# A change to a kernel

A Trainium2 kernel in Tile. Each change is traced through the code before it is run; then its result is given, and at the end why.

## The inputs

From the reference program:

~~~python
D_MODEL = 1024
BATCH = 1
SEQ = 1024
DEPTH = 1
DEC_BATCH = 8
DEC_SEQ = 4
PAST_LEN = 1024
PAGE_SIZE = 128
D_CONV = D_MODEL
CONV_WIDTH = 3
HEAD_DIM = 64
HEADS_PER_GROUP = 8
DILATED_GROUPS = ((128, 1), (512, 4), (2048, 16))
N_GROUPS = 3
D_ATT = HEADS_PER_GROUP * HEAD_DIM
D_QKV = N_GROUPS * D_ATT
D_FF = 4 * D_MODEL
N_BUCKETS = 32
MAX_DISTANCE = 2048
BLOCK = 128
N_MOD = 6
RMS_EPS = 1e-6
ATT_SCALE = HEAD_DIM ** -0.5
PROJ_SIZES = (D_CONV, D_CONV, D_CONV, D_QKV, D_QKV, D_QKV, D_MODEL, D_MODEL)
D_PROJ = 3 * D_CONV + 3 * D_QKV + 2 * D_MODEL
kernel_name = "gated_conv_dilated_swa_hybrid_step"
_drawn_inputs = setup_inputs
def setup_inputs(seed: int = 0) -> dict:
    key = jax.random.key(seed)
    ks = jax.random.split(key, 32)
    f32 = jnp.float32
    def nrm(k, shape, scale=1.0):
        return jax.random.normal(k, shape, f32) * scale
    wb = [min(w, PAST_LEN) for (w, _) in DILATED_GROUPS]
    kv = lambda kk, n: nrm(kk, (DEPTH, DEC_BATCH, n, HEADS_PER_GROUP, HEAD_DIM))
    return {
        "x_prompt": nrm(ks[0], (BATCH, SEQ, D_MODEL)),
        "x_sample": nrm(ks[1], (DEC_BATCH, DEC_SEQ, D_MODEL)),
        "c_prompt": nrm(ks[2], (BATCH, D_MODEL)),
        "c_sample": nrm(ks[3], (DEC_BATCH, D_MODEL)),
        "state_conv": nrm(ks[4], (DEPTH, DEC_BATCH, CONV_WIDTH - 1, D_CONV)),
        "cache_k1": kv(ks[5], wb[0]),
        "cache_v1": kv(ks[6], wb[0]),
        "cache_k2": kv(ks[7], wb[1]),
        "cache_v2": kv(ks[8], wb[1]),
        "cache_k3": kv(ks[9], wb[2]),
        "cache_v3": kv(ks[10], wb[2]),
        "rel_bias": nrm(ks[11], (N_BUCKETS, N_GROUPS * HEADS_PER_GROUP), 0.5),
        "norm1_g": 1.0 + nrm(ks[12], (DEPTH, D_MODEL), 0.02),
        "norm2_g": 1.0 + nrm(ks[13], (DEPTH, D_MODEL), 0.02),
        "w_ada": nrm(ks[14], (DEPTH, D_MODEL, N_MOD * D_MODEL), 0.5 * D_MODEL ** -0.5),
        "b_ada": nrm(ks[15], (DEPTH, N_MOD * D_MODEL), 0.02),
        "w_in": nrm(ks[16], (DEPTH, D_MODEL, D_PROJ), D_MODEL ** -0.5),
        "conv_w": nrm(ks[17], (DEPTH, CONV_WIDTH, D_CONV), CONV_WIDTH ** -0.5),
        "q_norm_g": 1.0 + nrm(ks[18], (DEPTH, HEAD_DIM), 0.02),
        "k_norm_g": 1.0 + nrm(ks[19], (DEPTH, HEAD_DIM), 0.02),
        "w_conv_out": nrm(ks[20], (DEPTH, D_CONV, D_MODEL), D_CONV ** -0.5),
        "w_attn_out": nrm(ks[21], (DEPTH, D_ATT, D_MODEL), D_ATT ** -0.5),
        "w_o": nrm(ks[22], (DEPTH, D_MODEL, D_MODEL), D_MODEL ** -0.5),
        "w_mlp_in": nrm(ks[23], (DEPTH, D_MODEL, D_FF), D_MODEL ** -0.5),
        "w_mlp_out": nrm(ks[24], (DEPTH, D_FF, D_MODEL), D_FF ** -0.5),
    }
def setup_inputs(seed=0):
    import zlib
    import numpy as np
    out = dict(_drawn_inputs(seed))
    spreads = {}
    factors = {'rel_bias': 5.202, 'norm2_g': 6.183, 'q_norm_g': 26.903, 'k_norm_g': 7.802}
    for name, (base, spread) in spreads.items():
        noise = np.random.default_rng([zlib.crc32(name.encode()), seed]).standard_normal(out[name].shape)
        drawn = base * np.exp(spread * noise) if base else spread * noise
        out[name] = __import__('jax').numpy.asarray(drawn.astype(out[name].dtype))
    for name, factor in factors.items():
        out[name] = (out[name] * factor).astype(out[name].dtype)
    return out
~~~

## The kernel

This version passes the check below. Parts that the changes do not touch are left out, as marked.

~~~python
from collections import deque
from contextlib import ExitStack
import numpy as np
import concourse.bass as bass
import concourse.tile as tile
from concourse import mybir
F32 = mybir.dt.float32
F32R = mybir.dt.float32r
AF = mybir.ActivationFunctionType
ALU = mybir.AluOpType
AX = mybir.AxisListType
PSUM = bass.MemoryType.PSUM
DRAM = bass.MemoryType.DRAM
P = 128
T = 1056
NP = 1024
CH = 352
NCH = 3
KD = 8
NPC2 = NP - 2 * CH
NB = 8
NT = 4
HD = 64
EPS = 1e-6
NEG = -1.0e30
LOW = -3.0e38
RW = 383
DIL = (1, 4, 16)
NBLK = 8
class Trunk:
    def __init__(self, ctx, tc, t):
# ... lines 32 to 35 left out
        self.ck = pool(name="chunks", bufs=8)
        self.wp = pool(name="weights", bufs=3)
        self.sm = pool(name="small", bufs=3)
# ... lines 39 to 44 stand in the diff
        self.act_load = 0.0
        self.dve_load = 0.0
    def page(self, name, shape=(P, T), dt=F32):
        return self.pg.tile(list(shape), dt, name=name, tag="pg")
# ... lines 49 to 54 stand in the diff
        n = 1
        for d in in_.shape[1:]:
            n *= d
        a, d = 0.2 + n / 1120.0, 0.12 + n / 960.0
        if self.act_load + a <= self.dve_load + d:
            self.act_load += a
            self.nc.scalar.copy(out, in_)
# ... lines 62 to 64 left out
    def slot(self):
        due = [f for n, f in self.later if n <= 1]
# ... lines 67 to 78 stand in the diff
            self.later = [(n - 1, f) for n, f in self.later if n > 1]
            for f in due:
                f()
    def flush_bg(self):
        while self.bg:
            for _ in self.bg.popleft():
                pass
    def split(self, hi, lo, src, n, hi_on="act", lo_on="dve"):
        nc = self.nc
        if hi_on == "act":
            nc.scalar.copy(hi, src)
        else:
            nc.vector.tensor_copy(hi, src)
        eng = nc.vector if lo_on == "dve" else nc.gpsimd
        eng.tensor_tensor(out=lo, in0=src, in1=hi.bitcast(F32), op=ALU.subtract)
    def plan_weights(self, srcs):
        self.srcs = srcs
        self.raw, self.wt = {}, {}
        self.nload = self.nprep = 0
    def load_to(self, i):
        while self.nload <= min(i, len(self.srcs) - 1):
            w = self.wp.tile([P, 1024], F32, name="wraw", tag="wraw", bufs=2)
            self.nc.sync.dma_start(out=w, in_=self.srcs[self.nload])
            self.raw[self.nload] = w
            self.nload += 1
    def prep_to(self, i):
        while self.nprep <= min(i, len(self.srcs) - 1):
            self.load_to(self.nprep)
            w = self.raw.pop(self.nprep)
            hi = self.wp.tile([P, 1024], F32R, name="whi", tag="whi", bufs=3)
            lo = self.wp.tile([P, 1024], F32R, name="wlo", tag="wlo", bufs=3)
            for s in (slice(0, 512), slice(512, 1024)):
                self.split(hi[:, s], lo[:, s], w[:, s], 512)
            self.wt[self.nprep] = (hi, lo)
            self.nprep += 1
            self.load_to(self.nprep + 1)
    def gemm(self, ps, w, blocks, ops):
        hi, lo = w
        seq = []
        for b, (xh, xl) in zip(blocks, ops):
            s = slice(b * P, (b + 1) * P)
            seq += [(hi[:, s], xh), (hi[:, s], xl), (lo[:, s], xh)]
        n = len(seq)
        for i, (a, x) in enumerate(seq):
# ... lines 123 to 129 stand in the diff
    def neg_rstd(self, out, ss, tmp, r0, eps_ap, eps):
        nc = self.nc
        nc.scalar.activation(tmp, ss, AF.Ln, bias=eps_ap)
        nc.scalar.activation(r0, tmp, AF.Exp, scale=-0.5)
        nc.scalar.activation(tmp, r0, AF.Square, scale=float(0.5 ** 0.5))
        nc.vector.scalar_tensor_tensor(out=tmp, in0=ss, scalar=eps, in1=tmp, op0=ALU.add, op1=ALU.mult)
        nc.vector.scalar_tensor_tensor(out=out, in0=tmp, scalar=1.5, in1=r0, op0=ALU.subtract, op1=ALU.mult)
# ... lines 137 to 234 stand in the diff
        for c in range(4):
            j = r * 16 + c * 4
# ... lines 237 to 243 stand in the diff
        nc.sync.dma_start(out=rel, in_=t["rel_bias"])
        self.z = [self.dp.tile([8, P * RW], F32, name=f"z{g}") for g in range(3)]
# ... lines 246 to 248 left out
        for g in range(3):
            oh = self.page("oh", (32, 384))
            nc.sync.dma_start(out=oh, in_=t["row_onehot"][g])
            ps = self.bank("o")
# ... lines 253 to 257 left out
        for g in range(3):
            src = rows[g]
# ... lines 260 to 263 left out
    def load_bias(self, g, j):
        nc = self.nc
        z = self.z[g]
        W = 256 if g < 2 else 128
        b = self.sm.tile([P, 2, 256], F32, name="bias", tag="bias", bufs=2)
        if g < 2:
            for hh in range(2):
                o = (2 * j + hh) * P * RW + 127
                nc.sync.dma_start(out=b[:, hh, :], in_=bass.AP(tensor=z.tensor, offset=z.offset + o, ap=[[RW - 1, P], [1, 256]]))
        else:
            nc.gpsimd.memset(b[:, :, 0:W], NEG)
            for hh in range(2):
                for q in range(2):
                    o = (2 * j + hh) * P * RW + 255
                    nc.sync.dma_start(out=b[64 * q:64 * q + 64, hh, 64 * q:64 * q + 64],
                                      in_=bass.AP(tensor=z.tensor, offset=z.offset + o, ap=[[RW - 1, 64], [1, 64]]))
        return b
    def perm(self, page, g, c):
# ... lines 282 to 286 left out
        L = NP // d
        a0 = n0 // d
        return page[:, 0:NP].rearrange("p (r a) -> p r a", r=d)[:, :, a0:a0 + n // d], d
    def put(self, page, g, c, fn):
        n = NPC2 if c == 2 else CH
        dst, d = self.perm(page, g, c)
        if d is None:
            fn(dst, slice(0, n), None)
        else:
            fn(dst, slice(0, n), d)
        if c == 2:
# ... lines 298 to 335 stand in the diff
                    in_=page[:, 0:NP].rearrange("p (r a) -> p r a", r=4)[:, :, P:2 * P])
                self.nc.sync.dma_start(out=o[j, :, 512:544], in_=page[:, NP:T])
            elif g == 0:
                self.nc.sync.dma_start(out=o[j], in_=page[:, NP - P:T])
            else:
                self.nc.sync.dma_start(out=o[j], in_=page)
        self.later.append((3, f))
    def v_epilogue(self, g, j, c, ps, st):
        if c == 0:
            st["v"] = self.page("v")
        def cp(dst, s, d):
            a = ps[:, s]
            if d is not None:
                a = a.rearrange("p (a r) -> p r a", r=d)
# ... lines 350 to 356 stand in the diff
        self.evac(st["h"][:, c * CH:(c + 1) * CH], ps[:, :CH])
    def conv_c(self, m, c, ps, st):
        nc = self.nc
        n = NPC2 if c == 2 else CH
        if c == 0:
            st["u"] = self.page("u", (P, NP + 2))
            st["us"] = self.sm.tile([P, NB, 6], F32, name="us", tag="us", bufs=2)
# ... lines 364 to 366 left out
        nc.vector.tensor_tensor(out=u[:, 2 + c * CH:2 + c * CH + n], in0=ps[:, :n], in1=h[:, c * CH:c * CH + n], op=ALU.mult)
# ... lines 368 to 383 left out
    def conv_b(self, m, c, ps, st):
# ... lines 385 to 389 left out
    def gate(self, i, c, ps, st):
        if c == 0:
            st["g"] = self.page("graw")
        gp = st["g"]
        self.evac(gp[:, c * CH:(c + 1) * CH], ps[:, :CH])
        if c == 2:
            self.later.append((3, lambda: self.nc.sync.dma_start(out=self.gate_d[i], in_=gp)))
    def attn_tiles(self, g):
        if g < 2:
            d = DIL[g]
            L = NP // d
            out = []
            for r in range(d):
                for q in range(L // P):
                    q0 = r * L + q * P
                    if q == 0:
                        out.append((q0, q0, 1, P, r, q))
                    else:
                        out.append((q0, q0 - P, 2, 0, r, q))
            return out
# ... lines 410 to 415 stand in the diff
            b = self.bank("o")
            for i in range(4):
                nc.tensor.transpose(b[:, i * P:(i + 1) * P], v[:, (4 * h + i) * P:(4 * h + i + 1) * P], self.ident)
            self.evac(vt[:, 4 * h:4 * h + 4, :], b.rearrange("p (i f) -> p i f", i=4))
            yield 450
        b = self.bank("o")
        nc.tensor.transpose(b[0:32, 0:P], v[:, NP:T], self.ident)
        self.evac(self.vnew[32 * g:32 * g + 32, j * P:(j + 1) * P], b[0:32, 0:P])
        yield 100
        tiles = self.attn_tiles(g)
        n = len(tiles)
        st = {}
        for i in range(n + 2):
            if i < n:
                self.att_scores(tiles[i], q, k, bias, st, i)
                yield 340.0 * 2
            if i >= 2:
                self.att_pv(tiles[i - 2], g, j, vt, st, i - 2)
                yield 430.0 * tiles[i - 2][2]
            if 1 <= i <= n:
                self.att_tr(tiles[i - 1], st, i - 1)
                yield 220.0 * tiles[i - 1][2]
    def att_scores(self, tl, q, k, bias, st, i):
        nc = self.nc
        q0, k0, nk, b0, _, _ = tl
        N = nk * P
        ps = [self.bank("s") for _ in range(2)]
        S = self.page("S", (P, 1024))
        ot = self.sm.tile([P, 2, 66], F32, name="ot", tag="ot", bufs=3)
        ng = self.sm.tile([P, 2], F32, name="ng", tag="ng", bufs=3)
        for x, (a, b) in enumerate((("hi", "hi"), ("hi", "lo"), ("lo", "hi"))):
            for hh in range(2):
                pr = slice(64 * hh, 64 * hh + 64)
                nc.tensor.matmul(ps[hh][:, :N], q[a][pr, q0:q0 + P], k[b][pr, k0:k0 + N], start=(x == 0), stop=(x == 2))
        for hh in range(2):
            nc.vector.tensor_tensor_reduce(
                out=S[:, hh * 256:hh * 256 + N], in0=ps[hh][:, :N], in1=bias[:, hh, b0:b0 + N],
                scale=1.0, scalar=LOW, op0=ALU.add, op1=ALU.max, accum_out=ot[:, hh, 64:65])
        nc.vector.tensor_scalar(ng, ot[:, :, 64], -1.0, None, op0=ALU.mult)
        for hh in range(2):
            s = S[:, hh * 256:hh * 256 + N]
            nc.scalar.activation(s, s, AF.Exp, bias=ng[:, hh:hh + 1], accum_out=ot[:, hh, 65:66])
        st[i] = (S, ot)
    def att_tr(self, tl, st, i):
        nk = tl[2]
        S, ot = st[i]
        ps = self.bank("pt")
        for hh in range(2):
            for kt in range(nk):
                c = hh * nk + kt
                self.nc.tensor.transpose(
                    ps[:, c * P:(c + 1) * P], S[:, hh * 256 + kt * P:hh * 256 + (kt + 1) * P], self.ident)
        self.evac(S[:, 512:512 + 2 * nk * P], ps[:, 0:2 * nk * P])
    def att_pv(self, tl, g, j, vt, st, i):
        nc = self.nc
        q0, k0, nk, _, r, qt = tl
        S, ot = st.pop(i)
        ps = self.bank("o")
        for hh in range(2):
            for kt in range(nk):
                c = hh * nk + kt
                nc.tensor.matmul(
                    ps[:, hh * HD:(hh + 1) * HD], S[:, 512 + c * P:512 + (c + 1) * P],
                    vt[:, k0 // P + kt, hh * HD:(hh + 1) * HD], start=(kt == 0), stop=(kt == nk - 1))
        self.evac(ot[:, :, 0:HD], ps[:, 0:P].rearrange("p (h d) -> p h d", h=2))
        o = self.o_d[g]
        cols = slice(2 * j * 66, (2 * j + 2) * 66)
        if g == 0:
            dst = o[q0:q0 + P, cols]
        elif g == 1:
            dst = o.rearrange("(a r) f -> r a f", r=4)[r, qt * P:(qt + 1) * P, cols]
        else:
            dst = o.rearrange("(a r) f -> r a f", r=16)[2 * r:2 * r + 2, :, cols]
        of = ot.rearrange("p h f -> p (h f)")
# ... lines 490 to 494 left out
    def decode(self):
        nc, t = self.nc, self.t
        qs, ks = self.samp
# ... lines 498 to 521 left out
        def take(n, ahead):
            while len(loaded) < min(n + ahead, len(plan)):
                shape, src = plan[len(loaded)]
# ... lines 525 to 547 left out
        ps = self.bank("pt")
# ... lines 549 to 551 left out
        ps = self.bank("pt")
# ... lines 553 to 561 left out
        for Q in range(2):
# ... lines 563 to 565 left out
            S = self.page("Sd", (P, 992))
# ... lines 567 to 597 left out
            pt = self.page("ptd", (P, 8, P))
# ... lines 599 to 641 left out
    def merge(self):
# ... lines 643 to 656 left out
        for p in range(4):
# ... lines 658 to 672 left out
            acc = self.page("oacc", (P, 16, HD))
# ... lines 674 to 691 left out
    def run(self):
        nc, t, c = self.nc, self.t, self.cp
        self.samp = [c.tile([P, 12, 32], F32, name=f"samp{i}") for i in range(2)]
# ... lines 695 to 700 left out
        units = [(g, j) for j in range(4) for g in range(3)]
# ... lines 702 to 705 left out
        jobs = []
# ... lines 707 to 713 left out
        for jb in jobs:
# ... lines 715 to 722 left out
        srcs += [t["w_o"][i] for _ in range(NCH) for i in range(8)]
# ... lines 724 to 727 left out
        for b in range(NBLK):
            if b + 1 < NBLK:
                ml.append(("i", b + 1, 0))
            ml += [("o", b, x) for x in range(4)]
            if b + 1 < NBLK:
                ml += [("i", b + 1, x) for x in range(1, 4)]
# ... lines 734 to 779 stand in the diff
        self.flush_bg()
        self.nc.sync.dma_start(out=t["u_out"], in_=self.uo)
        ybh, ybl = [], []
        def conv_yb(k):
# ... lines 784 to 786 left out
            ybh.append(h)
            ybl.append(l)
            def f():
                for ch in range(NCH):
# ... lines 791 to 801 left out
        for i in range(4):
            for x in range(2):
# ... lines 804 to 808 left out
                ma.append(o)
                for ch in range(NCH):
                    s = slice(ch * CH, (ch + 1) * CH)
                    ps = self.bank("g")
                    self.gemm(ps[:, :CH], self.wt[base + i], range(4 * x, 4 * x + 4),
                              [(self.oh[j][:, s], self.ol[j][:, s]) for j in range(4)])
# ... lines 815 to 820 stand in the diff
        sgs = {0: sig(0)}
        self.flush_later()
        mixh, mixl = {}, {}
        for ch in range(NCH):
            for a in range(3):
                n = min(3, KD - 3 * a)
# ... lines 827 to 830 left out
        for m in range(8):
            if m < 7:
                sgs[m + 1] = sig(m + 1)
            for ch in range(NCH):
                s = slice(ch * CH, (ch + 1) * CH)
                ps = self.bank("g")
                self.gemm(ps[:, :CH], self.wt[base + m], range(KD), [(ybh[k][:, s], ybl[k][:, s]) for k in range(KD)])
                y = self.chunk("mx")
                nc.vector.tensor_tensor(out=y, in0=ps[:, :CH], in1=sgs[m][:, s], op=ALU.mult)
                nc.vector.tensor_tensor(out=y, in0=y, in1=ma[m][:, s], op=ALU.add)
# ... lines 841 to 846 stand in the diff
        base += 8
        del ybh, ybl
        copies = self.cache_copies()
        x1 = []
        for k in range(KD):
            x = self.page("x1")
            nc.sync.dma_start(out=x, in_=t["xT"][:, k, :])
            x1.append(x)
        self.mul2 = c.tile([P, KD, 9], F32, name="mul2")
        self.mod_mul(self.mul2, 32, self.g2)
        add2 = self.modT[:, 24:32, :]
# ... lines 858 to 863 stand in the diff
            ss = ssb[:, :CH]
            for m in range(8):
                i = base + ch * 8 + m
                self.prep_to(i + 1)
                ps = self.bank("g")
                self.gemm(ps[:, :CH], self.wt.pop(i), range(KD), [(mixh[k, ch], mixl[k, ch]) for k in range(KD)])
                self.residual(x1[m], ps, gate1, m, ch)
                sq, sqh, sql = self.chunk("sq"), self.chunk("sqh", dt=F32R), self.chunk("sql", dt=F32R)
                nc.scalar.activation(sq, x1[m][:, s], AF.Square)
                self.split(sqh, sql, sq, CH, hi_on="dve", lo_on="pool")
# ... lines 874 to 880 stand in the diff
                    i = ch * KD + k
                    if i % 3 == 0:
# ... lines 883 to 895 stand in the diff
            hh, hl = hid[m]
            for ch in chs:
                s = slice(ch * CH, (ch + 1) * CH)
                ps = self.bank("g")
                self.gemm(ps[:, :CH], self.wt[i], range(KD), [(x2h[k, ch], x2l[k, ch]) for k in range(KD)])
                y = self.chunk("rl")
                nc.scalar.activation(y, ps[:, :CH], AF.Relu)
# ... lines 903 to 909 stand in the diff
            for y in range(2):
                m = 2 * x + y
                for ch in range(NCH):
                    s = slice(ch * CH, (ch + 1) * CH)
                    ps = self.bank("g")
                    self.gemm(ps[:, :CH], self.wt[i], range(4 * y, 4 * y + 4),
                              [(hid[b * 4 + k][0][:, s], hid[b * 4 + k][1][:, s]) for k in range(4)])
# ... lines 917 to 934 stand in the diff
            if kd == "i":
                mlp_in(base + i, b, x, [0, 1, 2])
            else:
                mlp_out(base + i, b, x)
        for _ in copies:
            pass
    def residual(self, x, ps, gate, m, c):
        nc = self.nc
        n = NPC2 if c == 2 else CH
        s = slice(c * CH, c * CH + n)
        nc.vector.scalar_tensor_tensor(out=x[:, s], in0=ps[:, :n], scalar=gate[:, m, 0:1], in1=x[:, s],
                                       op0=ALU.mult, op1=ALU.add)
        if c == 2:
            tmp = self.sm.tile([P, NB, NT], F32, name="rs", tag="rs", bufs=2)
# ... lines 949 to 964 left out
def _constants():
    f = np.float32
    c = {"ident": np.eye(P, dtype=f)}
    blk = np.zeros((P, P), f)
# ... lines 969 to 987 left out
    for tt in range(NT):
# ... lines 989 to 1037 left out
def _layout(i):
# ... lines 1039 to 1047 left out
    vec = np.zeros((P, 128), f)
# ... lines 1049 to 1052 left out
    vec[:, 88] = np.tile(i["q_norm_g"].reshape(HD), 2)
    vec[:, 89] = np.tile(i["k_norm_g"].reshape(HD), 2)
# ... lines 1055 to 1075 left out
    return {k: np.ascontiguousarray(d[k]) for k, _ in _IN}
def _results(r):
    y = r["yT"].transpose(1, 0, 2).reshape(1024, T).T
    yp, ys = y[:NP].reshape(1, NP, 1024), y[NP:].reshape(NB, NT, 1024)
    u = r["u_out"].transpose(1, 0, 2).reshape(1024, 18)
    p_conv = u[:, 0:2].T.reshape(1, 1, 2, 1024)
    s_conv = u[:, 2:].reshape(1024, NB, 2).transpose(1, 2, 0).reshape(1, NB, 2, 1024)
    pk, sk = [], []
    for g, d in enumerate(DIL):
        for n in ("k", "v"):
# ... lines 1086 to 1092 stand in the diff
            c = r[f"s{n}{g + 1}"]
            if n == "k":
                c = c.transpose(0, 3, 2, 1).reshape(NB, -1, 512)
            if g == 1 and n == "k":
                c = c.reshape(NB, 4, 128, 512).transpose(0, 2, 1, 3)
            if g == 2:
                c = c.reshape(NB, 16, 64, 512).transpose(0, 2, 1, 3)
            c = c.reshape(NB, -1, 512)
            if g < 2:
                c = c[:, NT:]
# ... lines 1103 to 1128 left out
~~~

## The check

Each version is built for the chip and then run in the instruction-level simulator with its race detector on. The run must end, and the outputs must be finite and agree with the reference within bounds. A version can fail by a data race, a semaphore race, a deadlock, NaN or inf, wrong values, a read of memory that it has not written, or a refusal by the build. The simulator fills memory that was never written with NaN and refuses most reads of bytes that still belong to an earlier tile. Tile gives a tile its slot at its first write; tiles of one tag take their slots in the order in which the code first writes them, while other ready work may be reordered; a deadlock over slots is found when the kernel is built.

## Change 1, to the kernel above

~~~diff
--- before.py
+++ after.py
@@ -39,6 +39,8 @@
         self.pp = pool(name="psum", bufs=1, space=PSUM)
         self.dp = pool(name="scratch", bufs=1, space=DRAM)
         self.bg = deque()
+        self.paced = deque()
+        self.pause = 0
         self.credit = 0.0
         self.rate = 0.0
         self.later = []
@@ -49,6 +51,7 @@
     def chunk(self, name, shape=(P, CH), dt=F32):
         return self.ck.tile(list(shape), dt, name=name, tag="ck")
     def bank(self, tag):
+        tag = {"ada": "s"}.get(tag, tag)
         bufs = {"g": 3, "s": 2}.get(tag, 1)
         return self.pp.tile([P, 512], F32, name="ps_" + tag, tag="ps_" + tag, bufs=bufs)
     def evac(self, out, in_):
@@ -67,12 +70,21 @@
         self.later = [(n - 1, f) for n, f in self.later if n > 1]
         for f in due:
             f()
-        self.credit = min(self.credit + self.rate, 4 * self.rate)
+        self.credit = min(self.credit + self.rate, 2 * self.rate) if self.bg else 0.0
         while self.bg and self.credit > 0:
             try:
-                self.credit -= next(self.bg[0])
+                cost = next(self.bg[0])
+                if cost is None:
+                    break
+                self.credit -= cost
             except StopIteration:
                 self.bg.popleft()
+        self.pause -= 1
+        while self.paced and self.pause <= 0:
+            try:
+                self.pause += next(self.paced[0])
+            except StopIteration:
+                self.paced.popleft()
     def flush_later(self):
         while self.later:
             due = [f for n, f in self.later if n <= 1]
@@ -123,7 +135,6 @@
             if i == n // 2 and n > 12:
                 self.slot()
             self.nc.tensor.matmul(ps, a, x, start=(i == 0), stop=(i == n - 1))
-        self.slot()
     def sumsq_mm(self, ss, ones, sqh, sql, start, stop):
         self.nc.tensor.matmul(ss, ones, sqh, start=start, stop=False)
         self.nc.tensor.matmul(ss, ones, sql, start=False, stop=stop)
@@ -137,98 +148,134 @@
     def modulate(self, k, c, src, r, mul_t, add_t, hi, lo):
         nc = self.nc
         y = self.chunk("y_mod")
-        nc.vector.tensor_tensor(out=y, in0=src, in1=r, op=ALU.mult)
+        if r is not None:
+            nc.vector.tensor_tensor(out=y, in0=src, in1=r, op=ALU.mult)
+            src = y
         n = NPC2 if c == 2 else CH
-        nc.vector.tensor_scalar(y[:, :n], y[:, :n], mul_t[:, k, 0:1], add_t[:, k, 0:1], op0=ALU.mult, op1=ALU.add)
+        if k % 2:
+            nc.scalar.activation(y[:, :n], src[:, :n], AF.Identity, bias=add_t[:, k, 0:1], scale=mul_t[:, k, 0:1])
+        else:
+            nc.vector.tensor_scalar(y[:, :n], src[:, :n], mul_t[:, k, 0:1], add_t[:, k, 0:1], op0=ALU.mult, op1=ALU.add)
         if c == 2:
-            v = y[:, n:CH].rearrange("p (b t) -> p b t", t=NT)
-            for tt, op in ((mul_t, ALU.mult), (add_t, ALU.add)):
+            v, w = (a[:, n:CH].rearrange("p (b t) -> p b t", t=NT) for a in (y, src))
+            for a, tt, op in ((w, mul_t, ALU.mult), (v, add_t, ALU.add)):
                 nc.vector.tensor_tensor(
-                    out=v, in0=v, in1=tt[:, k, 1:9].unsqueeze(2).to_broadcast([P, NB, NT]), op=op)
-        self.split(hi, lo, y, CH, lo_on="pool")
+                    out=v, in0=a, in1=tt[:, k, 1:9].unsqueeze(2).to_broadcast([P, NB, NT]), op=op)
+        self.split(hi, lo, y, CH, lo_on="pool" if k % 2 else "dve")
     def start(self):
         nc, t = self.nc, self.t
         c = self.cp
         self.cT = c.tile([P, KD, 32], F32, name="cT")
         nc.sync.dma_start(out=self.cT, in_=t["cT"])
-        xp = []
-        for k in range(KD):
-            x = self.page("x")
-            nc.sync.dma_start(out=x, in_=t["xT"][:, k, :])
-            xp.append(x)
+        xp = [self.page("x") for _ in range(KD)]
+        def load_x(ch):
+            s = slice(ch * CH, (ch + 1) * CH)
+            for k in range(KD):
+                nc.sync.dma_start(out=xp[k][:, s], in_=t["xT"][:, k, s])
+        load_x(0)
+        self.load_to(0)
         self.ident = c.tile([P, P], F32, name="ident")
         nc.scalar.dma_start(out=self.ident, in_=t["ident"])
         blk = c.tile([P, P], F32, name="blk")
         nc.scalar.dma_start(out=blk, in_=t["blk"])
         vec = c.tile([P, 128], F32, name="vec")
         nc.scalar.dma_start(out=vec, in_=t["vec"])
+        load_x(1)
+        wada = self.ada_loads(0, range(KD))
+        load_x(2)
+        self.load_to(1)
         self.b_ada, self.g1, self.g2 = vec[:, 0:48], vec[:, 48:56], vec[:, 56:64]
         self.cw = vec[:, 64:88].rearrange("p (a k) -> p a k", a=3)
-        self.qkg = c.tile([P, 2], F32, name="qkg")
-        nc.vector.tensor_scalar(self.qkg[:, 0:1], vec[:, 88:89], -1.0, None, op0=ALU.mult)
-        nc.vector.tensor_scalar(self.qkg[:, 1:2], vec[:, 89:90], -8.0, None, op0=ALU.mult)
         eps = c.tile([P, 2], F32, name="eps")
         nc.vector.memset(eps[:, 0:1], 1024 * EPS)
         nc.vector.memset(eps[:, 1:2], 64 * EPS)
         self.eps = eps
-        self.blk_r = c.tile([P, P], F32R, name="blk_r")
-        nc.vector.tensor_copy(self.blk_r, blk)
-        nc.vector.memset(blk, 1.0)
         self.ones_r = c.tile([P, P], F32R, name="ones_r")
-        nc.vector.tensor_copy(self.ones_r, blk)
+        one = self.page("one", (P, P))
+        nc.vector.memset(one, 1.0)
+        nc.vector.tensor_copy(self.ones_r, one)
         sig = self.chunk("sig", (P, KD * 32))
         cflat = self.cT.rearrange("p a b -> p (a b)")
         nc.scalar.activation(sig, cflat, AF.Sigmoid)
         nc.vector.tensor_tensor(out=cflat, in0=cflat, in1=sig, op=ALU.mult)
         nc.scalar.preload_act_table_set("natural_log_exp_and_others")
+        self.blk_r = c.tile([P, P], F32R, name="blk_r")
+        nc.vector.tensor_copy(self.blk_r, blk)
+        self.qkg = c.tile([P, 2], F32, name="qkg")
+        nc.vector.tensor_scalar(self.qkg[:, 0:1], vec[:, 88:89], -1.0, None, op0=ALU.mult)
+        nc.vector.tensor_scalar(self.qkg[:, 1:2], vec[:, 89:90], -8.0, None, op0=ALU.mult)
         self.modT = c.tile([P, 48, 9], F32, name="modT")
-        for _ in self.ada(0):
+        self.mul1 = c.tile([P, KD, 9], F32, name="mul1")
+        def stats(ch):
+            s = slice(ch * CH, (ch + 1) * CH)
+            ss = self.bank("ss")[:, :CH]
+            for k in range(KD):
+                sq = self.chunk("sq")
+                nc.scalar.activation(sq, xp[k][:, s], AF.Square)
+                nc.tensor.matmul(ss, one, sq, start=(k == 0), stop=(k == KD - 1))
+                if k % 2:
+                    yield 300
+            tmp, r0, r = self.chunk("ln"), self.chunk("r0"), self.chunk("r")
+            self.neg_rstd(r, ss, tmp, r0, eps[:, 0:1], 1024 * EPS)
+            yield 300
+            for k in range(KD):
+                nc.vector.tensor_tensor(out=xp[k][:, s], in0=xp[k][:, s], in1=r, op=ALU.mult)
+                if k % 2:
+                    yield 300
+        def apply(ch):
+            s = slice(ch * CH, (ch + 1) * CH)
+            for k in range(KD):
+                self.modulate(k, ch, xp[k][:, s], None, self.mul1, self.add1, self.xh[k][:, s], self.xl[k][:, s])
+                if k % 2:
+                    yield 300
+        def rest():
+            self.load_to(2)
+            yield from apply(1)
+            yield from stats(2)
+            yield from apply(2)
+        for ch in range(2):
+            for _ in stats(ch):
+                pass
+        self.prep_to(0)
+        for _ in self.ada(0, wada):
             pass
-        ss = [self.bank("g") for _ in range(NCH)]
-        for k in range(KD):
-            for ch in range(NCH):
-                s = slice(ch * CH, (ch + 1) * CH)
-                sq, sqh, sql = self.chunk("sq"), self.chunk("sqh", dt=F32R), self.chunk("sql", dt=F32R)
-                nc.scalar.activation(sq, xp[k][:, s], AF.Square)
-                self.split(sqh, sql, sq, CH, hi_on="dve", lo_on="pool")
-                self.sumsq_mm(ss[ch][:, :CH], self.ones_r, sqh, sql, k == 0, k == KD - 1)
-        self.mul1 = c.tile([P, KD, 9], F32, name="mul1")
         self.mod_mul(self.mul1, 8, self.g1)
         self.add1 = self.modT[:, 0:8, :]
         self.xh = [self.page("xh", dt=F32R) for _ in range(KD)]
         self.xl = [self.page("xl", dt=F32R) for _ in range(KD)]
-        for ch in range(NCH):
-            s = slice(ch * CH, (ch + 1) * CH)
-            tmp, r0, r = self.chunk("ln"), self.chunk("r0"), self.chunk("r")
-            self.neg_rstd(r, ss[ch][:, :CH], tmp, r0, eps[:, 0:1], 1024 * EPS)
-            for k in range(KD):
-                self.modulate(k, ch, xp[k][:, s], r, self.mul1, self.add1, self.xh[k][:, s], self.xl[k][:, s])
+        for _ in apply(0):
+            pass
+        self.bg.append(rest())
     def mod_mul(self, out, t0, g):
         nc = self.nc
         nc.vector.tensor_scalar(out, self.modT[:, t0:t0 + 8, :], -32.0, -32.0, op0=ALU.mult, op1=ALU.add)
         nc.vector.tensor_tensor(out=out, in0=out, in1=g.unsqueeze(2).to_broadcast([P, KD, 9]), op=ALU.mult)
-    def ada(self, r):
-        nc = self.nc
-        acc = self.bank("pt")
-        for k0 in range(0, KD, 4):
-            ws = {}
-            for k in range(k0, k0 + 4):
-                for h in range(2):
-                    w = self.page("wada", (P, 1024))
-                    nc.sync.dma_start(
-                        out=w, in_=self.t["w_ada"][k * P:(k + 1) * P, r * 2048 + h * 1024:r * 2048 + (h + 1) * 1024])
-                    ws[k, h] = w
-            yield 3000
-            for k in range(k0, k0 + 4):
-                for c in range(4):
-                    nc.tensor.matmul(
-                        acc[32 * c:32 * c + 32, :], self.cT[:, k, :], ws[k, c // 2][:, (c % 2) * 512:(c % 2 + 1) * 512],
-                        start=(k == 0), stop=(k == KD - 1), tile_position=(0, 32 * c))
-                yield 1000
+    def ada_loads(self, r, ks):
+        ws = {}
+        for k in ks:
+            for h in range(2):
+                w = self.page("wada", (P, 1024))
+                self.nc.sync.dma_start(
+                    out=w, in_=self.t["w_ada"][k * P:(k + 1) * P, r * 2048 + h * 1024:r * 2048 + (h + 1) * 1024])
+                ws[k, h] = w
+        return ws
+    def ada(self, r, ws=None):
+        nc = self.nc
+        acc = self.bank("ada")
+        for k in range(KD):
+            if r and k % 4 == 0:
+                ws = self.ada_loads(r, range(k, k + 4))
+                yield 8
+            for c in range(4):
+                nc.tensor.matmul(
+                    acc[32 * c:32 * c + 32, :], self.cT[:, k, :], ws[k, c // 2][:, (c % 2) * 512:(c % 2 + 1) * 512],
+                    start=(k == 0), stop=(k == KD - 1), tile_position=(0, 32 * c))
+            if k % 4 == 3:
+                yield 1
         m = self.page("ada_m", (P, 512))
         nc.vector.tensor_copy(m, acc)
-        tr = self.bank("o")
-        yield 1500
+        tr = self.bank("pt")
+        yield 1
         for b in range(4):
             nc.tensor.transpose(tr[:, b * P:(b + 1) * P], m[:, b * P:(b + 1) * P], self.ident)
         v = tr.rearrange("p (b c x) -> p c b x", b=4, x=32)
@@ -237,7 +284,7 @@
             nc.vector.tensor_tensor(
                 out=self.modT[:, j:j + 4, :], in0=v[:, c, :, 0:9],
                 in1=self.b_ada[:, j:j + 4].unsqueeze(2).to_broadcast([P, 4, 9]), op=ALU.add)
-        yield 500
+        yield 1
     def bias_rows(self):
         nc, t = self.nc, self.t
         rel = self.sm.tile([32, 24], F32, name="rel", tag="rel", bufs=1)
@@ -298,38 +345,38 @@
             fn(page[:, NP:T], slice(n, CH), None)
     def qk_epilogue(self, is_k, g, j, c, ps, st):
         nc = self.nc
+        if c == 0:
+            st["n"] = self.page("kn" if is_k else "qn")
+        qn = st["n"]
+        qc = qn[:, c * CH:(c + 1) * CH]
         sq, sqh, sql = self.chunk("sq"), self.chunk("sqh", dt=F32R), self.chunk("sql", dt=F32R)
         nc.scalar.activation(sq, ps[:, :CH], AF.Square)
-        self.split(sqh, sql, sq, CH, hi_on="dve", lo_on="pool")
-        if c == 0:
-            st["qn"] = self.page("kn" if is_k else "qn")
+        nc.scalar.copy(qc, ps[:, :CH])
+        self.split(sqh, sql, sq, CH, hi_on="dve")
         def second():
-            ssb = self.bank("ss")
-            ss = ssb[:, :CH]
+            ss = self.bank("ss")[:, :CH]
             self.sumsq_mm(ss, self.blk_r, sqh, sql, True, True)
             r0 = self.chunk("r0")
             self.neg_rstd(r0, ss, sq, r0, self.eps[:, 1:2], 64 * EPS)
-            gain = self.qkg[:, is_k:is_k + 1]
-            def mul(dst, s, d):
-                a, b = ps[:, s], r0[:, s]
-                if d is not None:
-                    a = a.rearrange("p (a r) -> p r a", r=d)
-                    b = b.rearrange("p (a r) -> p r a", r=d)
-                nc.vector.scalar_tensor_tensor(out=dst, in0=a, scalar=gain, in1=b, op0=ALU.mult, op1=ALU.mult)
-            self.put(st["qn"], g, c, mul)
+            nc.vector.scalar_tensor_tensor(
+                out=qc, in0=qc, scalar=self.qkg[:, is_k:is_k + 1], in1=r0, op0=ALU.mult, op1=ALU.mult)
             if c == 2:
-                qn = st["qn"]
                 hi, lo = self.page("hi", (P, NP), F32R), self.page("lo", (P, NP), F32R)
-                self.split(hi, lo, qn[:, 0:NP], NP, lo_on="pool")
                 st["hi"], st["lo"] = hi, lo
-                smp = self.samp[is_k]
-                nc.vector.tensor_copy(smp[:, 4 * g + j, :], qn[:, NP:T])
+                if g == 0:
+                    self.split(hi, lo, qn[:, 0:NP], NP, lo_on="pool")
+                else:
+                    d = DIL[g]
+                    h3, l3 = (a.rearrange("p (r a) -> p r a", r=d) for a in (hi, lo))
+                    self.split(h3, l3, qn[:, 0:NP].rearrange("p (a r) -> p r a", r=d), NP, lo_on="pool")
+                nc.vector.tensor_copy(self.samp[is_k][:, 4 * g + j, :], qn[:, NP:T])
                 if is_k:
-                    self.store_kv(self.t["k_out"], g, j, qn)
-        self.later.append((1, second))
-    def store_kv(self, dst, g, j, page):
+                    w = (P, 512, NP)[g]
+                    self.later.append((3, lambda: nc.sync.dma_start(out=self.t["k_out"][g][j], in_=qn[:, NP - w:T])))
+        self.later.append((3, second))
+    def store_v(self, g, j, page):
         def f():
-            o = dst[g]
+            o = self.t["v_out"][g]
             if g == 1:
                 self.nc.sync.dma_start(
                     out=o[j, :, 0:512].rearrange("p (r a) -> p r a", r=4),
@@ -350,7 +397,7 @@
             self.evac(dst, a)
         self.put(st["v"], g, c, cp)
         if c == 2:
-            self.store_kv(self.t["v_out"], g, j, st["v"])
+            self.store_v(g, j, st["v"])
     def conv_h(self, m, c, ps, st):
         if c == 0:
             st["h"] = self.page("h")
@@ -410,6 +457,10 @@
         return [(p * P, p * P, 1, 0, p, 0) for p in range(8)]
     def attention(self, g, j, q, k, v):
         nc = self.nc
+        for _ in range(3):
+            yield None
+        while self.paced:
+            yield None
         bias = self.load_bias(g, j)
         vt = self.page("vt", (P, 8, P))
         for h in range(2):
@@ -734,46 +785,52 @@
         srcs += [t["w_mlp_in"][b * 4 + x] if kd == "i" else t["w_mlp_out"][b * 4 + x] for kd, b, x in ml]
         self.plan_weights(srcs)
         self.start()
-        self.load_to(1)
-        self.prep_to(0)
         self.bg.append(self.bias_rows())
-        self.bg.append(self.ada(1))
-        self.bg.append(self.ada(2))
+        self.paced.append(self.ada(1))
+        self.paced.append(self.ada(2))
         self.rate = 700.0
         st = {}
         conv_st = {}
         pend = None
-        for ji, jb in enumerate(jobs):
+        order = [(ji, ch) for ch in range(NCH) for ji in range(3)] + [(ji, ch) for ji in range(3, len(jobs)) for ch in range(NCH)]
+        for ji, ch in order:
+            jb = jobs[ji]
             kd = jb[0]
-            for ch in range(NCH):
-                s = slice(ch * CH, (ch + 1) * CH)
-                ps = self.bank("g")
-                self.gemm(ps[:, :CH], self.wt[ji], range(KD),
-                          [(self.xh[k][:, s], self.xl[k][:, s]) for k in range(KD)])
-                if kd in "qk":
-                    if ch == 0:
-                        st[kd] = {}
-                    self.qk_epilogue(int(kd == "k"), jb[1], jb[2], ch, ps, st[kd])
-                elif kd == "v":
-                    if ch == 0:
-                        st["v"] = {}
-                    self.v_epilogue(jb[1], jb[2], ch, ps, st["v"])
-                elif kd == "g":
-                    if ch == 0:
-                        st["g"] = {}
-                    self.gate(jb[1], ch, ps, st["g"])
-                else:
-                    {"h": self.conv_h, "c": self.conv_c, "b": self.conv_b}[kd](jb[1], ch, ps, conv_st)
+            s = slice(ch * CH, (ch + 1) * CH)
+            ps = self.bank("g")
+            self.gemm(ps[:, :CH], self.wt[ji], range(KD),
+                      [(self.xh[k][:, s], self.xl[k][:, s]) for k in range(KD)])
+            if kd in "qk":
                 if ch == 0:
-                    self.prep_to(ji + 1)
-                if kd == "v" and ch == 2:
-                    g, j = jb[1], jb[2]
-                    self.bg.append(self.attention(g, j, st["q"], st["k"], st["v"]["v"]))
-                    if (g, j) == units[-1]:
-                        self.bg.append(self.decode())
-                        self.bg.append(self.merge())
-                    self.rate = 560.0
-            self.wt.pop(ji)
+                    st[kd] = {}
+                self.qk_epilogue(int(kd == "k"), jb[1], jb[2], ch, ps, st[kd])
+            elif kd == "v":
+                if ch == 0:
+                    st["v"] = {}
+                self.v_epilogue(jb[1], jb[2], ch, ps, st["v"])
+            elif kd == "g":
+                if ch == 0:
+                    st["g"] = {}
+                self.gate(jb[1], ch, ps, st["g"])
+            else:
+                {"h": self.conv_h, "c": self.conv_c, "b": self.conv_b}[kd](jb[1], ch, ps, conv_st)
+            if ji < 3:
+                if ch == 0:
+                    self.prep_to(min(ji + 1, 2))
+                elif ch == 2 and ji:
+                    self.prep_to(ji + 2)
+            elif ch == 0:
+                self.prep_to(ji + 1)
+            if kd == "v" and ch == 2:
+                g, j = jb[1], jb[2]
+                self.bg.append(self.attention(g, j, st["q"], st["k"], st["v"]["v"]))
+                if (g, j) == units[-1]:
+                    self.bg.append(self.decode())
+                    self.bg.append(self.merge())
+                self.rate = 1500.0 if (g, j) == units[-1] else 540.0
+            if ch == 2:
+                self.wt.pop(ji)
+            self.slot()
         base = nb
         print("bg left after projection", len(self.bg))
         self.flush_later()
@@ -815,6 +872,7 @@
                     nc.vector.tensor_tensor(out=o[:, s], in0=ps[:, :CH], in1=sgs[m][:, s], op=ALU.mult)
                     if ch == 0 and x == 0:
                         self.prep_to(base + i + 1)
+                    self.slot()
                 del sgs[m]
             self.wt.pop(base + i)
         base += 4
@@ -841,6 +899,7 @@
                 self.split(mixh[m, ch], mixl[m, ch], y, CH, lo_on="pool")
                 if ch == 0:
                     self.prep_to(base + m + 1)
+                self.slot()
             del sgs[m]
             ma[m] = None
             self.wt.pop(base + m)
@@ -858,6 +917,7 @@
         gate1, gate2 = self.modT[:, 16:24, :], self.modT[:, 40:48, :]
         nc.scalar.preload_act_table_set("natural_log_exp_and_others")
         x2h, x2l, x2p = {}, {}, []
+        self.rate = 1000.0
         for ch in range(NCH):
             s = slice(ch * CH, (ch + 1) * CH)
             ssb = self.bank("ss")
@@ -874,7 +934,9 @@
                 def f(ss=ss, sqh=sqh, sql=sql, m=m):
                     self.sumsq_mm(ss, self.ones_r, sqh, sql, m == 0, m == KD - 1)
                 self.later.append((2, f))
+                self.slot()
             def tail(ch=ch, s=s, ss=ss):
+                yield 1
                 tmp, r0, r = self.chunk("ln"), self.chunk("r0"), self.chunk("r")
                 self.neg_rstd(r, ss, tmp, r0, self.eps[:, 0:1], 1024 * EPS)
                 for k in range(KD):
@@ -883,13 +945,14 @@
                         x2p[:] = [self.page("x2h", (P, 3, CH), F32R), self.page("x2l", (P, 3, CH), F32R)]
                     x2h[k, ch], x2l[k, ch] = x2p[0][:, i % 3], x2p[1][:, i % 3]
                     self.modulate(k, ch, x1[k][:, s], r, self.mul2, add2, x2h[k, ch], x2l[k, ch])
-            self.later.append((2, tail))
+                    yield 500
+            self.later.append((2, lambda tail=tail: self.bg.append(tail())))
             for m in range(KD):
                 mixh.pop((m, ch))
                 mixl.pop((m, ch))
         base += 24
         hid = {}
-        def mlp_in(i, b, x, chs):
+        def mlp_in(i, b, x, chs, ahead=1):
             m = b * 4 + x
             if chs[0] == 0:
                 hid[m] = (self.page("hh", dt=F32R), self.page("hl", dt=F32R))
@@ -903,7 +966,8 @@
                 nc.scalar.activation(y, y, AF.Square)
                 self.split(hh[:, s], hl[:, s], y, CH, hi_on="dve", lo_on="dve")
                 if ch == chs[0]:
-                    self.prep_to(i + 1)
+                    self.prep_to(i + ahead)
+                self.slot()
             if chs[-1] == 2:
                 self.wt.pop(i)
         def mlp_out(i, b, x):
@@ -917,18 +981,20 @@
                     self.residual(x1[m], ps, gate2, m, ch)
                     if ch == 0 and y == 0:
                         self.prep_to(i + 1)
+                    self.slot()
                     if b == NBLK - 1:
                         nc.sync.dma_start(out=t["yT"][:, m, s], in_=x1[m][:, s])
             self.wt.pop(i)
             if x == 3:
                 for k in range(4):
                     hid.pop(b * 4 + k)
-        mlp_in(base, 0, 0, [0, 1])
-        mlp_in(base + 1, 0, 1, [0, 1])
-        mlp_in(base, 0, 0, [2])
-        mlp_in(base + 1, 0, 1, [2])
+        for x in range(3):
+            mlp_in(base + x, 0, x, [0, 1], int(x < 2))
+        self.flush_bg()
+        for x in range(3):
+            mlp_in(base + x, 0, x, [2], 1 + int(x > 0))
         for i, (kd, b, x) in enumerate(ml):
-            if i < 2:
+            if i < 3:
                 continue
             for _ in range(2):
                 f = next(copies, None)
@@ -1086,7 +1152,7 @@
             o = r[f"{n}_out{g}"].reshape(512, -1)
             w = o.shape[1] - 32
             p = o[:, :w].T
-            if d > 1:
+            if d > 1 and n == "v":
                 p = p.reshape(d, w // d, 512).transpose(1, 0, 2)
             pk.append(np.ascontiguousarray(p.reshape(1, 1, w, 8, HD)))
             s = o[:, w:].T.reshape(NB, NT, 512)
~~~

### Trace

1. Diff, in order:
 - `paced`, `pause` are new. `bank("ada")` maps to tag `ps_s`.
 - `slot()`: the credit cap becomes 2*rate, a `None` cost breaks out, and the paced queue is served after bg. `gemm` drops its trailing `self.slot()`.
 - `modulate`: `r` may be None; odd k uses ScalarE.
 - `start`: x arrives in 352-column slices. `stats(ch)` uses bank `ss` and `ck` chunks. `apply(ch)` is new. `rest()` goes onto bg.
 - `ada`: loads are split off, accumulator in `s`, transposes in `pt`.
 - `qk_epilogue`: raw copy to page `qn`, `second` delayed by 3, permutation moved into the split. `store_v` replaces `store_kv`.
 - `attention` waits for paced to empty.
 - `run`: the first three jobs are ordered by chunk, with explicit slots.
 - w_o stage: `tail` becomes a generator on bg. MLP start: three tiles, with `flush_bg`.
 - `_results`: only v is un-permuted.

2. PSUM count. `bufs = {"g": 3, "s": 2}.get(tag, 1)` gives g 3, s 2, o 1, pt 1, ss 1, which is 8 banks of 2 KiB. The total fits. `ss` has one buffer.

3. Does `ada` in `s` collide with attention scores? `attention` yields `None` `while self.paced`, so no score tile is taken through `slot()` until both generators end. The accumulator is one `s` tile, and its four matmul outputs start at partitions 0, 32, 64 and 96, in four quadrants, so each `start` clears only its own quadrant's bits, as the Trainium skill's PSUM page states for zero regions. Nothing wrong is found there.

4. `modulate` with r None. For even k, `tensor_scalar` reads `src`. For odd k, `activation` Identity reads it with [P,1] bias and scale. At c == 2, n = 320 and the 32 sample columns get `w*mul` into v, then `v+add`. That covers all 352 columns of y before the split. Legal engines, SBUF operands.

5. Permutation of k. Before, `put` permuted the page and stored it; now `qn` stays in natural order. The split reads `"p (a r) -> p r a"` and writes `"p (r a) -> p r a"`, the same map. `k_out` gets `qn[:, NP - w:T]`, width w+32, and `_results` skips the reshape for k. For g=1, w=512 gives the last 512 positions. Consistent.

6. `stats(ch)` holds one `ss` tile across yields: `ss = self.bank("ss")[:, :CH]`, then eight pairs of `chunk("sq")` and matmul, with a yield after each odd k. For ch 0 and 1 it is drained inside `start`, so nothing comes between. For ch 2 it runs from bg in `rest`. Question: can another user of `ss` come into the code's order while that tile is open? The other user at this stage is `second`.

7. Slots by hand. At the first job `self.later` is empty, credit is 0, rate is 700, and bg[0] is `rest()`, with `bias_rows` behind it. Each job-chunk has a slot at i == 12 of 24 and one at its end.
 - Slot 1 (middle of job 0, ch 0): credit 700, three costs of 300, left -200. `apply(1)` reaches k = 5.
 - Epilogue of job 0, ch 0: if it is q, `self.later.append((3, second))`.
 - Slot 2: later 3 to 2. Credit 500, two steps: `apply(1)` k = 6,7; then `stats(2)` takes `ss` and does k = 0,1. Left -100.
 - Slot 3 (middle of job 1): later 2 to 1. Credit 600, two steps: k = 2,3 and 4,5. Left 0, loop stops.
 - Slot 4 (end of job 1): `second` is due, and `for f in due: f()` stands before the bg loop. It is traced now. Then credit 700: k = 6,7 of `stats(2)`, and after that `neg_rstd`.
 So `second` falls between the k = 5 and k = 6 work of the open `ss` tile.

8. Which job is first? The lines filling `jobs` are left out. `self.attention(g, j, st["q"], st["k"], st["v"]["v"])` at v's last chunk needs q and k of that unit earlier, and the chunk-interleaved handling of exactly three jobs fits the q, k, v of the first unit. With either q or k at index 0 the count of step 7 holds, since both use `qk_epilogue`. A conv job first would shift it; that remains the uncertainty.

9. Could Tile reorder its way out? `second` writes a new `ss` tile with `self.sumsq_mm(ss, self.blk_r, ...)`. With one buffer this waits for the release of the `stats(2)` tile, which needs all its accessors: matmuls k = 6 and 7 and the Ln read. Those matmuls stand behind the blocked one in the code. They need `sq = self.chunk("sq")` for k = 6, of tag `ck`. In `second`, `r0 = self.chunk("r0")` is also tag `ck`, first written by `nc.scalar.activation(r0, tmp, AF.Exp, scale=-0.5)`, which stands earlier in the code than the k = 6 Square. First writes of one tag keep the code's order.

10. The cycle: sq(k=6) first write waits for r0's first write; r0 waits for Exp, for Ln, for `second`'s matmuls into `ss`; those wait for release of the `stats(2)` bank; that release waits for the matmul that reads sq(k=6). Do the eight `ck` slots help? No, the block is order of first write, not a shortage of slots. Does `second`'s Ln write a spare chunk? It writes the existing `sq`, but r0 still stands in between. No line closes the cycle.

11. Remaining places. The w_o `tail` as a generator takes `chunk("ln")` only after its first yield and shares `ss` with the next chunk's sums, whose first `sumsq_mm` is delayed by 2. `tail` reads `ss` at its second step; rate 1000 against a cost of 1 lets it take that step in the slot where it is queued, before the next chunk's first sum is due, provided bg is otherwise empty. `flush_bg()` before the `[2]` chunks completes x2 for ch 2. In `mlp_in`, three weight tiles are live against `bufs=3`, and prep runs ahead only after a pop once `ahead` is 0. Nothing firmer than the cycle appears here.

12. Forecast: the cycle between the single `ss` bank and the `ck` first-write order is met when the kernel is built, before any value is computed, and depends on no schedule, only on a q or k job coming first. The expected outcome is a deadlock over slots.

Verdict before the run: it deadlocks (chance of passing: 8 in 100).

### Result

The version deadlocked.

~~~text
DeadlockException: Deadlock detected!
Tile ps_ss_515 (needed by I-516, InstMatmult from kernel.py::139) is waiting for a slot of tag 'ps_ss' (without tag= or offset=, a tile's tag is its name) of pool 'psum' (bufs=1); all of that tag's slots are held by ps_ss_455.
If the tiles on a line above must be live at the same time, raise bufs= for their tag or give some of them another tag.
  line 1191, in kernel: with tile.TileContext(nc) as tc:
~~~

## Trying a fix

Steps 6 to 10 found it. `ps_ss_515` is the tile of `second`; its first write, I-516 at kernel.py::139, is the first matmul of `sumsq_mm`. `ps_ss_455`, holding the only `ps_ss` slot, is the tile that `stats(2)` keeps open over yields. `stats` needs another bank.

~~~diff
--- before.py
+++ after.py
@@ -209,5 +209,5 @@
         def stats(ch):
             s = slice(ch * CH, (ch + 1) * CH)
-            ss = self.bank("ss")[:, :CH]
+            ss = self.bank("o")[:, :CH]
             for k in range(KD):
                 sq = self.chunk("sq")
~~~

`second` now waits for no tile that `stats` keeps open, so the order of `ck` first writes closes no cycle. In the printed code tag `o` serves `bias_rows` and `attention`, both behind `rest()` on `bg`, while `ada` uses `s` and `pt`. PSUM stays at 8 banks, and costs and slots are unchanged. One held `r`, two epilogues and an `r0` fill at most eight `ck` slots. A hidden fault in page slots or the later stages remains the main risk. Chance of passing: 77 in 100.

The patched version passed the check.

The run confirms that the cycle is gone with the sums in tag `o` and that the page and later-stage risks did not stop the check; the patched version was not run on a chip. It does not confirm the `ck` count as a limit. The patch cures the fault and keeps `second` delayed and `stats(2)` paced. Its sums now share one bank with `bias_rows`, which stands behind `rest()` on `bg` anyway. No other printed place shows the same slip.

## Why change 1 failed

Rules that suffice for the deadlock here are that a tile's slot is free only after all its accessors, while tiles of one tag are first written in the code's order. The second half stands in the section on the check. The first is how Tile releases a tile, and the message shows the one `ps_ss` slot still held. That `ck` is the second tag is read from the code, as the message does not name it. Before the change `second` also used the single `ss` bank, but the input sums used `self.bank("g")` and were finished inside `start`, so no callback could be traced in the middle of them.

On a chip. The build stops while the instructions are being ordered, so no program exists and nothing reaches a chip.

The trace in hindsight. The forecast was right, and by the real cause. Step 7 decided it: its credits recount as -200, -100 and 0, and `second` falls due in slot 4 ahead of k = 6 and 7. Steps 9 and 10 closed the cycle through `ck`; the message confirms the bank and its holder but does not print the `ck` link. The last sentence of step 10, "No line closes the cycle", is false as worded and contradicts the rest of the step: the cycle is closed, and no line breaks it. Step 9 lists the accessors of the `stats(2)` tile incompletely: besides the Ln, the first `scalar_tensor_tensor` of `neg_rstd` also reads `ss`, which does not change the cycle. Step 8 rested on left-out lines: that q or k is job 0. Had the first such job been index 1, its `second` would fall in slot 6, after the Ln of `stats(2)` was traced in slot 4, so the result supports the guess. The places that step 11 left as "Nothing firmer" are unchanged in the patched version, which passed.

To carry over. When work holding the last free slot of a tag, as any tile of a single-buffered tag does, becomes a generator that yields while the tile is open, count the slots by hand and check whether a deferred callback traced in between asks for the same tag, and whether the first-write order of another shared tag keeps the holder from finishing.
